# A change to a kernel

A Trainium2 kernel in raw Bass. Each change is traced through the code before it is run; then its result is given, and at the end why.

## The inputs

From the reference program:

~~~python
D_MODEL = 1024
BATCH = 1
SEQ = 256
DEPTH = 1
MEM_LEN = 256
D_MIX = D_MODEL
SSD_DIM = D_MIX // 2
SSD_HEAD_DIM = 64
SSD_HEADS = SSD_DIM // SSD_HEAD_DIM
SSD_GROUPS = 2
SSD_STATE = 64
CONV_K = 4
CHUNK = 128
SB_DIM = D_MIX - SSD_DIM
SB_HEAD_DIM = 64
SB_HEADS = SB_DIM // SB_HEAD_DIM
Q_BLOCK = 128
XA_HEADS = 4
XA_HEAD_DIM = 128
XA_DIM = XA_HEADS * XA_HEAD_DIM
D_FF = 4 * D_MODEL
EPS = 1e-5
GN = SSD_GROUPS * SSD_STATE
CONV_DIM = SSD_DIM + 2 * GN
IN_DIM = SSD_DIM + CONV_DIM + SSD_HEADS + 3 * SB_DIM
DEPTH_2 = 2
N_MIXERS = 2
N_CONV_LAYERS = (DEPTH_2 + N_MIXERS - 1) // N_MIXERS
N_NSA_LAYERS = DEPTH_2 // N_MIXERS
CONV_WIDTH = 31
N_HEADS = 16
HEAD_DIM = 64
N_KV = 4
GROUP = N_HEADS // N_KV
ROT_DIM = HEAD_DIM // 4
ROPE_THETA = 500000.0
CMP_LEN = 32
CMP_STRIDE = 16
CMP_HIDDEN = 256
SEL_LEN = 64
SEL_TOPK = 16
WINDOW = 512
D_FF_2 = 2816
FFN_CONV_WIDTH = 3
EPS_2 = 1e-6
PROJ_SIZES = (N_HEADS * HEAD_DIM,) + (N_KV * HEAD_DIM,) * 6 + (3 * N_HEADS,)
def setup_inputs(seed=0):
    out = dict(first_inputs(seed))
    for name, value in second_inputs(seed + 1).items():
        if name != "x":
            out[name + "_2"] = value
    return out
def setup_inputs(seed=0):
    import zlib
    import numpy as np
    out = dict(_drawn_inputs(seed))
    spreads = {}
    factors = {'conv_b': 3.416,
     'ssd_norm_g': 4.237,
     'sb_norm_g': 4.076,
     'norm_xa_g': 8.0,
     'norm_mem_g': 8.0,
     'norm_ff_g': 3.09,
     'conv_b_pw1_2': 3.88,
     'conv_ln_b_2': 4.075,
     'nsa_q_norm_2': 8.0,
     'nsa_kc_norm_2': 8.0,
     'nsa_ks_norm_2': 8.0,
     'nsa_kw_norm_2': 8.0,
     'nsa_pe_k_2': 8.0,
     'ffn_b_dw_2': 4.377}
    for name, (base, spread) in spreads.items():
        noise = np.random.default_rng([zlib.crc32(name.encode()), seed]).standard_normal(out[name].shape)
        drawn = base * np.exp(spread * noise) if base else spread * noise
        out[name] = __import__('jax').numpy.asarray(drawn.astype(out[name].dtype))
    for name, factor in factors.items():
        out[name] = (out[name] * factor).astype(out[name].dtype)
    return out
~~~

## The kernel

This version passes the check below. Parts that the changes do not touch are left out, as marked.

~~~python
from contextlib import ExitStack
import numpy as np
import concourse.bass as bass
from concourse import mybir
P = 128
T = 256
TT = T // P
D = 1024
KD = D // P
CH = 1024
RAW = 6
SPL = 4
# ... lines 13 to 78 left out
Y_BASE = {"mem": 0, "mixer": 8, "xa": 16, "pw2": 20, "nsa": 28}
SUMMED = ["xa", "ff", "ffn2_0", "ffn2_1"]
def program(nc, x_d, mem_d, stream_d, vec_d, const_d, small_d, out_d):
    stack = ExitStack()
    with stack:
# ... lines 84 to 86 left out
        def sem(name):
            if name not in sems:
                sems[name] = stack.enter_context(nc.semaphore(name))
            return sems[name]
        X = sb("X", [P, KD, T])
        G = sb("G", [P, KD, T])
        GY = sb("GY", [P, KD, T])
        SQ = sb("SQ", [P, KD, T])
        XH, XL = sb("XH", [P, KD, T], F32R), sb("XL", [P, KD, T], F32R)
        YH, YL = sb("YH", [P, KD, T], F32R), sb("YL", [P, KD, T], F32R)
# ... lines 97 to 113 left out
        A = group([("XP", [P, 6, T + 4], F32), ("CV", [P, 6, T], F32), ("XB", [P, 6, T], F32),
                   ("ZT", [P, 4, T], F32), ("QT", [P, 4, T], F32), ("KT", [P, 2, 4, T], F32),
                   ("V", [P, TT, 512], F32), ("MEM", [P, KD, T], F32),
                   ("MK", [P, 4, T], F32), ("MV", [P, TT, 512], F32),
                   ("DTR", [P, TT, 8], F32), ("DT", [P, TT, 8], F32), ("DTE", [P, TT, 8], F32), ("AN", [P, TT, 8], F32),
                   ("EAL", [P, 8], F32), ("ABC", [P, TT, 8, P], F32), ("MM0", [P, 8, P], F32),
# ... lines 120 to 140 left out
        SG, AT, UPAD, CX, CD, MU, DG = (B[n] for n in ("SG", "AT", "UP", "CX", "CD", "MU", "DG"))
        C = group([("GU", [P, 2, T], F32), ("UH", [P, 2, T], F32R), ("UL", [P, 2, T], F32R),
                   ("TA", [P, 2, T], F32), ("AP_", [P, 2, T + 2], F32), ("CA", [P, 2, T], F32),
# ... lines 144 to 158 stand in the diff
        raw_loaded = [sem(f"raw_loaded{i}") for i in range(RAW)]
        w_high, w_low, w_used = sem("w_high"), sem("w_low"), sem("w_used")
        acc_free = sem("acc_free")
        x_ready, xh_ready, xl_ready = sem("x_ready"), sem("xh_ready"), sem("xl_ready")
        gy_ready, yh_ready, yl_ready = sem("gy_ready"), sem("yh_ready"), sem("yl_ready")
        sq_ready, nps_ready, rstd_ready = sem("sq_ready"), sem("nps_ready"), sem("rstd_ready")
        dve_chain, act_chain, pool_chain = sem("dve_chain"), sem("act_chain"), sem("pool_chain")
# ... lines 166 to 171 left out
        def con(name, a=0, b=None):
            w = dict(CONSTS)[name]
            return CON[:, CCOL[name] + a:CCOL[name] + (w if b is None else b)]
# ... lines 175 to 189 left out
        class Chain:
            def __init__(self, eng, sem_):
                self.eng, self.sem, self.base, self.k, self.turn, self.per = eng, sem_, 0, 0, None, 0
            def add(self, ins):
                self.k += 1
                ins.then_inc(self.sem, 1)
                return self.value()
# ... lines 197 to 199 left out
            def link(self, ins):
                self.eng.wait_ge(self.sem, self.add(ins))
# ... lines 202 to 223 left out
        XSTAT = DSX[:, :].rearrange("p (s a t) -> p s a t", s=3, a=2)
# ... lines 225 to 240 left out
        def SEG_P(h):
            return XB[:, 2 * (h % 2):2 * (h % 2) + 2, :]
        def XO(h):
# ... lines 244 to 265 stand in the diff
            return TILE["nsa_ks"] + n if n < 6 else TILE["nsa_q2"] + n - 6
        def pe_nsa(pe, tile, token_major, three, rstd_columns, chunk_ready, acc_ready):
            def head_sums(n):
# ... lines 269 to 272 left out
                pe.matmul(mis[:, 0, 0:w], con("block_ones"), SH[:, n % 2, 0:w], start=True, stop=True,
                          skip_group_check=True).then_inc(sem("hn_ps"), 1)
            def rotate(n):
# ... lines 276 to 278 left out
                x = KN[:, n % 2] if n < 4 else QN[:, n - 4]
                pe.matmul(mis[:, 1, 0:T], con("rope"), x, start=True, stop=True,
# ... lines 281 to 286 left out
            for tt in range(TT):
# ... lines 288 to 326 left out
            def cmp_scores():
# ... lines 328 to 330 left out
                for tt in range(TT):
                    for j in range(8):
                        ins = pe.matmul(big[:, tt, 32 * j:32 * j + P], QN[:, j, tt * P:tt * P + P], KB[:, j // 4, :],
# ... lines 334 to 347 left out
                    compress_out()
            head_sums(NORMED)
            token_major(START["nsa_v"], TILE["nsa_v"], XH, XL, halfway=cmp_scores)
# ... lines 351 to 405 stand in the diff
                for s_ in range(2):
                    for tt in range(TT):
                        ins = pe.transpose(acc[:, 1, s_ * T + tt * P:s_ * T + tt * P + P],
# ... lines 409 to 425 stand in the diff
                act.wait_ge(acc_free, ready)
                act.activation(SH[:, n % 2], QR[:, n % 2], ACT.Square).then_inc(sem("hsq_done"), 1)
            def head_rstd(n):
                act.wait_ge(sem("hn_ps"), n + 1)
                w = T if n < NORMED else 60
                link(act.activation(LH[:, n % 2, 0:w], mis[:, 0, 0:w], ACT.Ln, bias=EPS[:, 1:2], scale=1.0 / 64))
                if n >= 2:
                    act.wait_ge(sem("hqn_done"), n - 1)
                act.activation(RH[:, n % 2, 0:w], LH[:, n % 2, 0:w], ACT.Exp, scale=-0.5).then_inc(sem("hrs_done"), 1)
# ... lines 435 to 437 left out
            for kv in range(2):
# ... lines 439 to 441 left out
                for gp in range(2):
                    src = KCV[64 * gp:64 * gp + 64, 2 * kv:2 * kv + 2, :]
                    dst = CBUF[:, kv].rearrange("p (b a) t -> p b a t", a=2)[:, :, gp, :]
                    act.dma_start(dst[0:64], src).then_inc(sem(f"cbuf_loaded{kv}"), 16)
                    act.dma_start(dst[64:128, :, 0:T - 1], src[:, :, 1:T]).then_inc(sem(f"cbuf_loaded{kv}"), 16)
            def z_high(kv):
                act.wait_ge(sem("zf_done"), kv + 1)
                act.activation(ZH[:, kv], ZF[:, kv], ACT.Copy).then_inc(sem("zh_done"), 1)
            for n in range(NORMED + 1):
# ... lines 451 to 457 left out
                if n == 4:
                    z_high(1)
                    act.wait_ge(sem("gate_done2"), 1)
                    act.activation(GT[:, :, :], GT[:, :, :], ACT.Exp, scale=-1.0).then_inc(sem("gate_exp"), 1)
                if n == 5:
                    sp.to(START["nsa_q2"] + AHEAD)
                    for kv in range(2):
                        act.wait_ge(acc_free, TILE["ck_w1"] + kv + 1)
                        act.activation(HE[0:60, kv], H1T[0:60, kv], ACT.Exp, scale=-1.0).then_inc(sem("h1_exp"), 1)
            act.wait_ge(sem("kc_copied"), 1)
            act.activation(SH[:, NORMED % 2, 0:60], KC[:, :], ACT.Square).then_inc(sem("hsq_done"), 1)
            head_rstd(NORMED)
            sp.to(START["nsa_v"] + 2 + 4)
# ... lines 471 to 506 stand in the diff
                scaled(KCV[:, i], TILE["nsa_kc"] + i, wait=False)
                sp.to(START["nsa_kc"] + i + 1 + AHEAD)
            def normed(n):
                dve.wait_ge(sem("hrs_done"), n + 1)
                x = KN[:, n % 2] if n < 4 else QN[:, n - 4]
                g = vec("ks_g") if n < 2 else vec("kw_g") if n < 4 else GQ8[:, 0:1]
                dve.scalar_tensor_tensor(x, QR[:, n % 2], g, RH[:, n % 2], ALU.mult, ALU.mult).then_inc(sem("hqn_done"), 1)
            def rotated(n):
                x = KN[:, n % 2] if n < 4 else QN[:, n - 4]
                if n >= 6:
                    dve.wait_ge(sem("hp_done"), n - 5)
                dve.wait_ge(sem("hqn_done"), n + 1)
                link(dve.tensor_tensor(T1[:, n % 2], x, con("cos"), ALU.mult))
                dve.wait_ge(sem("rope_ps"), n + 1)
# ... lines 521 to 530 stand in the diff
                for a in range(2):
                    x = CBUF[:, kv, :, 16 * a:16 * a + 240].rearrange("p g (n b two) -> p b g n two", b=8, two=2)[:, :, :, :, 0]
                    v = VEC[:, VCOL[pe_] + 8 * a:VCOL[pe_] + 8 * a + 8].unsqueeze(2).unsqueeze(2).broadcast_to([P, 8, 4, N_CMP])
                    last = ch.add(dve.tensor_tensor(ZF[:, kv, 8 * a:8 * a + 8, :].rearrange("p b (g n) -> p b g n", g=4),
                                                    x, v, ALU.add))
                dve.wait_ge(dve_chain, last)
                dve.sem_inc(sem("zf_done"), 1)
            def z_low(kv):
                dve.wait_ge(sem("zh_done"), kv + 1)
                dve.tensor_tensor(ZL[:, kv], ZF[:, kv], ZH[:, kv].bitcast(F32), ALU.subtract).then_inc(sem("zl_done"), 1)
            def gate_inputs():
                dve.wait_ge(sem("rst_ps"), 2)
                link(dve.tensor_copy(RST[:, :], big[:, 2, 0:2]))
                dve.wait_ge(sem("gate_ps"), 1)
                for tt in range(TT):
                    last = ch.add(dve.tensor_scalar(GT[:, tt], big[:, 3, 64 * tt:64 * tt + 48], RST[:, tt:tt + 1], None,
# ... lines 547 to 553 stand in the diff
            def hidden_tiles():
                for kv in range(2):
                    c, t = START["ck_w1"] + 4 * kv, TILE["ck_w1"] + kv
                    sp.to(c + 4 + AHEAD)
                    used(c + 3)
                    dve.tensor_copy(H1T[0:60, kv], acc[0:60, t % 2, 0:T]).then_inc(acc_free, 1)
            def hidden_turned():
                dve.wait_ge(sem("h1_ps"), 1)
                h1 = big[:, 0, :].rearrange("p (v t n) -> p v t n", v=2, t=2)
                ch.add(dve.tensor_copy(H1[:, :, :], h1[:, 0, :, 0:60]))
                for s_ in range(2):
                    for ht in range(2):
                        o = HREP[:, s_, ht, :].rearrange("p (i e n) -> p i e n", i=4, e=2)[:, :, :, 0:N_CMP]
                        x = h1[:, 1, ht, 30 * s_:30 * s_ + 30].rearrange("p (e n) -> p e n", e=2).unsqueeze(1).broadcast_to(
                            [P, 4, 2, N_CMP])
                        last = ch.add(dve.tensor_copy(o, x))
                dve.wait_ge(dve_chain, last)
                dve.sem_inc(sem("hrep_done"), 1)
            def compressed():
# ... lines 573 to 575 left out
                dve.tensor_tensor(VB[:, :, :], big[:, 1, 0:T].rearrange("p (s d) -> p s d", s=2),
                                  con("v_mask").unsqueeze(1).broadcast_to([P, 2, P]), ALU.mult).then_inc(sem("vb_done"), 1)
            for n in range(NORMED + 2):
# ... lines 579 to 595 left out
                if n == 4:
# ... lines 597 to 599 left out
                    dve.reciprocal(GT[:, :, :], GT[:, :, :]).then_inc(sem("gates"), 1)
# ... lines 601 to 626 left out
            mask = lambda name: con(name).rearrange("p (t n) -> p t n", t=2)[:, :, 0:N_CMP].unsqueeze(2).broadcast_to(
                [P, 2, 16, N_CMP])
            link(dve.tensor_tensor(by_tile, big[:, 0:2, 0:T].rearrange("p t (h n) -> p t h n", h=16)[:, :, :, 0:N_CMP],
                                   mask("cmp_neg"), ALU.add))
            link(dve.tensor_reduce(CM[:, 0, :], s_all, AX, ALU.max))
            link(dve.tensor_tensor(s_all, s_all, CM[:, 0, :].unsqueeze(2).broadcast_to([P, 32, N_CMP]), ALU.subtract))
            dve.sem_inc(sem("sc_in"), 1)
            def compressed_softmax():
                dve.wait_ge(sem("sc_exp"), 1)
                link(dve.tensor_tensor(by_tile, by_tile, mask("cmp_01"), ALU.mult))
                link(dve.tensor_reduce(CM[:, 1, :], s_all, AX, ALU.add))
                link(dve.tensor_scalar(CM[:, 1, :], CM[:, 1, :], 1e-30, None, ALU.max))
                link(dve.reciprocal(CM[:, 2, :], CM[:, 1, :]))
                dve.wait_ge(sem("gates"), 1)
                gate = GT.rearrange("p t (h x) -> p (t h) x", x=3)[:, :, 0]
                link(dve.tensor_tensor(CM[:, 3, :], CM[:, 2, :], gate, ALU.mult))
                dve.tensor_tensor(PC[:, :, 0:N_CMP], s_all, CM[:, 3, :].unsqueeze(2).broadcast_to([P, 32, N_CMP]),
                                  ALU.mult).then_inc(sem("pc_done"), 1)
            sp.to(START["nsa_out"] + AHEAD)
            used(START["nsa_v"] + 3)
# ... lines 647 to 703 stand in the diff
            sp.dma_start(VEC[:], vec_d).then_inc(sem("vec_loaded"), 16)
            for i in range(4):
                if i == 1:
# ... lines 707 to 730 left out
        def _(pe):
# ... lines 732 to 831 left out
            pe.transpose(big[:, 3, 256:384], XB[:, 4, 0:P], con("ident")).then_inc(sem("bt_ps"), 1)
# ... lines 833 to 854 left out
            def scores(h):
                p = h // 2
                if h >= 2:
                    pe.wait_ge(sem("sb_arg"), h - 1)
                z, k = big[:, h % 2, :], KT[:, h % 2, p, :]
                pe.matmul(z[:, 0:T], k[:, 0:P], QT[:, p, :], start=True, stop=True, skip_group_check=True)
                pe.matmul(z[:, T:T + P], k[:, P:T], QT[:, p, P:T], start=False, stop=True,
                          skip_group_check=True).then_inc(sem("sb_z"), 1)
# ... lines 863 to 886 left out
            def outputs(h):
                half, p = slice(64 * (h % 2), 64 * (h % 2) + 64), h // 2
                pe.wait_ge(sem("sb_w"), h + 1)
                if p >= 2:
                    pe.wait_ge(sem("os_done"), p - 1)
                o, w = big[half, 2 + p % 2, 0:T], SBW[:, h % 2, :]
                pe.matmul(o, V[:, 0, 64 * h:64 * h + 64], w[:, 0:T], start=True, stop=False, skip_group_check=True)
                pe.matmul(o[:, P:T], V[:, 1, 64 * h:64 * h + 64], w[:, T:T + P], start=False, stop=True,
                          skip_group_check=True).then_inc(sem("sb_o"), 1)
# ... lines 896 to 928 left out
            def xa_out(h):
                pe.wait_ge(sem("xa_pt"), h + 1)
                if h >= 2:
                    pe.wait_ge(yl_ready, Y_BASE["xa"] + h - 1)
# ... lines 933 to 947 left out
            for i in range(4):
                c = START["xo"] + i
                chunk_ready(c)
                for m in range(2):
                    t = TILE["xo"] + 2 * i + m
                    acc_ready(t)
                    for k in range(4):
                        if i == 0 and m == 0:
                            pe.wait_ge(yl_ready, Y_BASE["xa"] + k + 1)
# ... lines 957 to 1025 left out
            for j in range(KD):
                tile(START["pw2"] + j, TILE["pw2"] + j, YH, YL, base=(yl_ready, Y_BASE["pw2"]) if j == 0 else None)
            def ffn(i):
# ... lines 1029 to 1039 left out
                    cs, ts, us = C0 + 3 * js - 1, T0 + 2 * js, base_u + js
                    step(plus(t, 12, cs), plus(t, 8, ts), plus(t, 4, us), cs, ts, js - 1, js == 1)
                pe.wait_ge(u_low, base_u + UP_TILES)
                c = C0 + 3 * UP_TILES - 1
                wide(c, c % SPL, (UP_TILES - 1) % 2, False, True)
            ffn(0)
            pe_nsa(pe, tile, token_major, three, rstd_columns, chunk_ready, acc_ready)
            for j in range(KD):
                tile(START["nsa_out"] + j, TILE["nsa_out"] + j, YH, YL, base=(yl_ready, Y_BASE["nsa"]) if j == 0 else None)
            ffn(1)
        @block.scalar
        def _(act):
            ch = Chain(act, act_chain)
            link = ch.link
            def high(turn, per, cs):
# ... lines 1055 to 1057 left out
                act.activation(WH[:, cs % SPL], WR[:, cs % RAW], ACT.Copy).then_inc(w_high, 1)
            sp = Splitter(high)
            def prep_one(name, k):
# ... lines 1061 to 1064 left out
                act.activation(XH[:, k], X[:, k], ACT.Copy, scale=gain(name, k)).then_inc(xh_ready, 1)
# ... lines 1066 to 1069 left out
            def rstd(name, out):
                act.wait_ge(nps_ready, NORM[name] + 1)
                e = EPS[:, int(NORM[name] > NORM["final"]):int(NORM[name] > NORM["final"]) + 1]
                link(act.activation(LNV[:, :], mis[:, 0, 0:T], ACT.Ln, bias=e, scale=1.0 / NORM_DIM.get(name, D)))
                act.activation(out[:, :], LNV[:, :], ACT.Exp, scale=-0.5).then_inc(rstd_ready, 1)
            def y_high(stage, k):
                act.wait_ge(gy_ready, GY_BASE[stage] + k + 1)
                act.activation(YH[:, k], GY[:, k], ACT.Copy).then_inc(yh_ready, 1)
# ... lines 1078 to 1104 left out
            act.activation(DTE[:, :, :], DTE[:, :, :], ACT.Ln, bias=1.0).then_inc(sem("dte_done"), 1)
            sp.to(START["mem_k"] + 2 + AHEAD)
            act.wait_ge(sem("ds_in"), 1)
            act.activation(DS[:, :], DS[:, :], ACT.Exp).then_inc(sem("ds_done"), 1)
            act.wait_ge(sem("seg_ps"), 2)
            act.activation(EA[:, :, :], big[:, 2:4, :].rearrange("p a (h l) -> p (a h) l", h=4),
                           ACT.Exp).then_inc(sem("ea_done"), 1)
            for c in range(TT):
                act.wait_ge(sem("seg_done"), 8 * c + 8)
                act.activation(SEG[c], SEG[c], ACT.Exp).then_inc(sem("seg_exp"), 1)
                sp.to(START["mem_k"] + 3 + c + AHEAD)
            def sb_soft(h):
# ... lines 1117 to 1120 left out
                act.activation(e, e, ACT.Ln, bias=1.0).then_inc(sem("sb_ln"), 1)
            def sb_exp(h):
                act.wait_ge(sem("sb_arg"), h + 1)
                w = SBW[:, h % 2, 0:384]
                act.activation(w, w, ACT.Exp).then_inc(sem("sb_we"), 1)
# ... lines 1126 to 1150 left out
            def xa_exp(h):
                act.wait_ge(sem("xa_nm"), h + 1)
                for tt in range(TT):
                    ch.add(act.activation(SEG_P(h)[:, tt, :], big[:, h % 2, tt * T:tt * T + T], ACT.Exp,
                                          bias=XSTAT[:, 0, h % 2, tt:tt + 1], accum_out=XSTAT[:, 1, h % 2, tt:tt + 1]))
                act.wait_ge(act_chain, ch.value())
                act.sem_inc(sem("xa_p"), 1)
            for i in range(XA_HEADS + 3):
# ... lines 1159 to 1162 left out
                if 2 <= i <= XA_HEADS + 1:
                    h = i - 2
                    act.wait_ge(sem("xa_t"), h + 1)
                    act.activation(XPT(h).rearrange("p m t -> p (m t)"), big[:, 2, :],
                                   ACT.Copy).then_inc(sem("xa_pt"), 1)
                if i >= 3:
                    h = i - 3
                    act.wait_ge(sem("xa_o"), h + 1)
                    act.activation(YH[:, h], XO(h), ACT.Copy).then_inc(yh_ready, 1)
# ... lines 1172 to 1176 left out
            def u_split(turn, per, us):
                act.wait_ge(gu_ready, plus(turn, per, us + 1))
                act.activation(UH[:, us % 2], GU[:, us % 2], ACT.Copy).then_inc(u_high, 1)
# ... lines 1180 to 1203 left out
            def conv_out(p):
                act.wait_ge(sem("taps_ps"), p + 1)
                for r in range(2):
                    act.activation(CX[:, 2 * p + r], big[:, 2 * (p % 2) + r, 0:T], ACT.Copy).then_inc(sem("cx_whole"), 1)
# ... lines 1208 to 1210 left out
            for j in range(8):
                sp.to(C0 + 2 * j + 1 + AHEAD)
                act.wait_ge(acc_free, TILE["pw1"] + 2 * j + 1)
                act.activation(SG[:, j % 2], SG[:, j % 2], ACT.Sigmoid,
                               bias=vec("b_pw1", 2 * j)).then_inc(sem("gate_done"), 1)
# ... lines 1216 to 1224 left out
            for k in range(KD):
                act.wait_ge(gy_ready, GY_BASE["pw2"] + k + 1)
                silu = ch.add(act.activation(GY[:, k], GY[:, k], ACT.Silu, bias=vec("ln_b", k), scale=vec("ln_g", k)))
                if k >= 1:
                    act.wait_ge(act_chain, silu - 1)
                    act.activation(YH[:, k - 1], GY[:, k - 1], ACT.Copy).then_inc(yh_ready, 1)
            act.wait_ge(act_chain, silu)
            act.activation(YH[:, KD - 1], GY[:, KD - 1], ACT.Copy).then_inc(yh_ready, 1)
# ... lines 1233 to 1271 left out
        def _(dve):
            ch = Chain(dve, dve_chain)
            link = ch.link
            def low(turn, per, cs):
                dve.wait_ge(w_high, plus(turn, per, cs + 1))
                dve.tensor_tensor(WL[:, cs % SPL], WR[:, cs % RAW], WH[:, cs % SPL].bitcast(F32),
                                  ALU.subtract).then_inc(w_low, 1)
            sp = Splitter(low)
            def x_low(name, k, done=None):
# ... lines 1281 to 1283 left out
                dve.scalar_tensor_tensor(XL[:, k], X[:, k], gain(name, k), XH[:, k].bitcast(F32), ALU.mult,
                                         ALU.subtract).then_inc(xl_ready, 1)
            def used(c, turn=0, per=0):
                dve.wait_ge(w_used, plus(turn, per, c + 1))
            def scaled(out, ts, turn=0, per=0, wait=True):
                dve.tensor_tensor(out, acc[:, ts % 2, 0:T], RS[:, :], ALU.mult).then_inc(acc_free, 1)
                if wait:
                    dve.wait_ge(acc_free, plus(turn, per, ts + 1))
            def add_square(name, k, before=[0]):
# ... lines 1293 to 1295 left out
                if k > 1:
                    dve.wait_ge(dve_chain, before[0])
# ... lines 1298 to 1302 left out
            def residual(ts, k, name):
                dve.tensor_tensor(X[:, k], acc[:, ts % 2, 0:T], X[:, k], ALU.add).then_inc(x_ready, 1)
# ... lines 1305 to 1379 left out
            dve.tensor_copy(ABC.rearrange("p c h l -> p (c h) l"),
                            AN.rearrange("p c h -> p (c h)").unsqueeze(2).broadcast_to([P, 16, P])).then_inc(
                sem("abc_done"), 1)
            def mem_key(j):
                sp.to(START["mem_k"] + j + 1 + AHEAD)
                used(START["mem_k"] + j)
                dve.tensor_copy(MK[:, j], acc[:, (TILE["mem_k"] + j) % 2, 0:T]).then_inc(acc_free, 1)
# ... lines 1387 to 1401 left out
            dve.tensor_tensor(DS[:, :], ACL[:, 2, :], ACL[:, 0, :], ALU.subtract).then_inc(sem("ds_in"), 1)
# ... lines 1403 to 1405 left out
            dve.tensor_tensor(XCD[:, :].rearrange("p (h d) -> p h d", h=8), XC[:, 0].rearrange("p (h d) -> p h d", h=8),
                              DS[:, :].unsqueeze(2).broadcast_to([P, 8, 64]), ALU.mult).then_inc(sem("xcd_done"), 1)
            for c in range(TT):
# ... lines 1409 to 1411 left out
                for h in range(8):
                    dve.tensor_scalar(SEG[c][:, h, :], big[:, 2 * c + h // 4, (h % 4) * P:(h % 4 + 1) * P],
                                      ACL[:, c, h:h + 1], 0.0, ALU.subtract, ALU.min).then_inc(sem("seg_done"), 1)
# ... lines 1415 to 1426 left out
            dve.tensor_copy(ST[:, :], mis[:, 0, 0:256]).then_inc(sem("ce_done"), 1)
# ... lines 1428 to 1451 left out
            for i in range(SB_HEADS + 1):
# ... lines 1453 to 1463 left out
                if i == SB_HEADS:
                    used(START["mem_v"] + 3)
                    for tt in range(TT):
                        dve.tensor_copy(MV[:, tt], acc[:, (TILE["mem_v"] + tt) % 2, :]).then_inc(acc_free, 1)
# ... lines 1468 to 1484 left out
            for i in range(XA_HEADS + 3):
# ... lines 1486 to 1503 left out
                if i >= 3:
                    h = i - 3
                    dve.wait_ge(yh_ready, Y_BASE["xa"] + h + 1)
                    dve.tensor_tensor(YL[:, h], XO(h), YH[:, h].bitcast(F32),
                                      ALU.subtract).then_inc(yl_ready, 1)
# ... lines 1509 to 1545 left out
            def add_wide(c, layer, ready, count=1, norm=None):
                for b in range(4):
# ... lines 1548 to 1552 left out
                    dve.tensor_tensor(x, big[:, b, :], x, ALU.add).then_inc(ready, count)
# ... lines 1554 to 1578 left out
            def gated(j):
                dve.wait_ge(acc_free, TILE["pw1"] + 2 * j + 2)
                dve.wait_ge(sem("gate_done"), j + 1)
                dve.scalar_tensor_tensor(UPAD[:, j, CONV_W - 1:], AT[:, j % 2], vec("b_pw1", 2 * j + 1), SG[:, j % 2],
                                         ALU.add, ALU.mult).then_inc(sem("up_ready"), 1)
            own = CONV_W - PE_TAPS
            tapped = [0, 0]
            def taps(p, first, stop):
                for m in range(first, stop):
# ... lines 1588 to 1597 left out
                    else:
                        dve.wait_ge(dve_chain, tapped[n % 2])
# ... lines 1600 to 1625 left out
            for k in range(KD):
                dve.tensor_tensor(CX[:, k], CX[:, k], MU[:, :], ALU.subtract).then_inc(sem("cx_centred"), 1)
            rstd_done("ln")
            for k in range(KD):
                dve.tensor_tensor(GY[:, k], CX[:, k], RS2[:, :], ALU.mult).then_inc(gy_ready, 1)
            for j in range(KD):
                used(START["pw2"] + j)
                t = TILE["pw2"] + j
                dve.scalar_tensor_tensor(X[:, j], acc[:, t % 2, 0:T], vec("b_pw2", j), X[:, j], ALU.add,
                                         ALU.add).then_inc(x_ready, 1)
                after_residual(j, "ffn2_0")
                sp.to(START["pw2"] + j + 1 + AHEAD)
            def ffn(i):
                C0, T0 = START[f"ffn{i}"], TILE[f"ffn{i}"]
                base_u, base_s = FF_TILES + i * UP_TILES, i * UP_TILES
                def step(turn, js, ca):
# ... lines 1642 to 1654 left out
                    dve.scalar_tensor_tensor(CA[:, s], APD[:, s, 2:2 + T], w(2), CA[:, s], ALU.mult,
                                             ALU.add).then_inc(sem("fconv_done"), 1)
# ... lines 1657 to 1692 left out
        def _(pool):
            def diagonals(j):
                w = VEC[:, VCOL["w_dw"] + CONV_W * j:VCOL["w_dw"] + CONV_W * j + PE_TAPS]
                pool.tensor_tensor(DG[:, j // 2, :, j % 2, :], con("ident2").unsqueeze(1).broadcast_to([P, PE_TAPS, 64]),
                                   w.unsqueeze(2).broadcast_to([P, PE_TAPS, 64]), ALU.mult).then_inc(sem("diagonals"), 1)
# ... lines 1698 to 1701 left out
            def y_low(stage, k):
                pool.wait_ge(yh_ready, Y_BASE[stage] + k + 1)
                pool.tensor_tensor(YL[:, k], GY[:, k], YH[:, k].bitcast(F32), ALU.subtract).then_inc(yl_ready, 1)
            def u_low_part(turn, per, us):
                pool.wait_ge(sem("u_high"), plus(turn, per, us + 1))
                pool.tensor_tensor(UL[:, us % 2], GU[:, us % 2], UH[:, us % 2].bitcast(F32),
                                   ALU.subtract).then_inc(sem("u_low"), 1)
# ... lines 1709 to 1768 left out
def kernel(**inputs):
# ... lines 1770 to 1774 left out
    nsa = np.split(a["nsa_w_in_2"][0], list(np.cumsum([1024] + [256] * 6)), axis=1)
# ... lines 1776 to 1846 left out
~~~

## The check

Each version is built for the chip and then run in the instruction-level simulator with its race detector on. The run must end, and the outputs must be finite and agree with the reference within bounds. A version can fail by a data race, a semaphore race, a deadlock, NaN or inf, wrong values, a read of memory that it has not written, or a refusal by the build. The simulator fills memory that was never written with NaN and refuses most reads of bytes that still belong to an earlier tile.

## Change 1, to the kernel above

~~~diff
--- before.py
+++ after.py
@@ -144,15 +144,15 @@
                    ("SA", [P, 2, T], F32), ("VA", [P, 2, T], F32)])
         GU, UH, UL, TA, APD, CA, SA, VA = (C[n] for n in ("GU", "UH", "UL", "TA", "AP_", "CA", "SA", "VA"))
         E = group([("HS", [P, 6, 2, T], F32),
-                   ("QN", [P, 8, T], F32), ("QP", [P, 8, T], F32), ("KN", [P, 2, T], F32), ("KZ", [P, 2, 4, T], F32),
+                   ("QN", [P, 8, T], F32), ("QP", [P, 8, T], F32), ("KN", [P, 2, T], F32), ("KR", [P, 4, T], F32),
                    ("KCV", [P, 4, T], F32), ("CBUF", [P, 2, 4, T], F32),
-                   ("NV", [P, TT, 512 + 64], F32), ("GT", [P, TT, 48], F32),
+                   ("NV", [P, TT, 512], F32), ("GT", [P, TT, 48], F32),
                    ("ZF", [P, 2, 16, 60], F32),
                    ("H1T", [P, 2, T], F32), ("H1", [P, 2, 60], F32), ("KB", [P, 2, P], F32),
                    ("KC", [P, 60], F32), ("VB", [P, 2, P], F32), ("GQ8", [P, 2], F32),
                    ("CM", [P, 4, 32], F32),
-                   ("RM", [P, 2, 6, 4], F32), ("RM3", [P, 2, 2, 3], F32),
-                   ("IDR", [P, P], F32R), ("NCR", [P, P], F32R)])
+                   ("RM", [P, 3, 2, 4], F32), ("RM3", [P, 3, 2, 3], F32), ("RG", [P, 3, 2, 3], F32),
+                   ("IDR", [P, P], F32R), ("NCR", [P, 2, P], F32R)])
         acc = stack.enter_context(nc.psum_tensor("acc", [P, 2, 512], F32))
         big = stack.enter_context(nc.psum_tensor("big", [P, 4, 512], F32))
         mis = stack.enter_context(nc.psum_tensor("mis", [P, 2, 512], F32))
@@ -244,22 +244,23 @@
             return (big[:, 3, 0:T], mis[:, 1, 0:T])[h % 2]
         def XPT(h):
             return CV[:, 2 * (h % 2):2 * (h % 2) + 2, :]
-        HS, QN, QP, KN, KZ, KCV, CBUF, NV, GT = (E[n] for n in ("HS", "QN", "QP", "KN", "KZ", "KCV", "CBUF", "NV", "GT"))
+        HS, QN, QP, KN, KR, KCV, CBUF, NV, GT = (E[n] for n in ("HS", "QN", "QP", "KN", "KR", "KCV", "CBUF", "NV", "GT"))
         ZF, H1T, H1, KB, KC, VB, GQ8 = (E[n] for n in ("ZF", "H1T", "H1", "KB", "KC", "VB", "GQ8"))
         ZH, ZL = (y.rearrange("p k t -> p (k t)")[:, 0:1920].rearrange("p (s b n) -> p s b n", s=2, b=16)
                   for y in (YH, YL))
-        CM, RM, RM3, IDR, NCR = (E[n] for n in ("CM", "RM", "RM3", "IDR", "NCR"))
+        CM, RM, RM3, RG, IDR, NCR = (E[n] for n in ("CM", "RM", "RM3", "RG", "IDR", "NCR"))
         PCT = H1T
         SC, PC = (GY[:, i:i + 2, :].rearrange("p k (a n) -> p (k a) n", n=16) for i in (0, 2))
         HREP = GY[:, 4:6, :].rearrange("p s (h m) -> p s h m", h=2)
-        OT = GY[:, 6:8, :].rearrange("p s (t f) -> p s t f", t=2)
         HE = GY[:, 6:8, :]
-        OB = KCV[:, 0:2, :].rearrange("p s (b t f) -> p s b t f", b=2, t=2)
         QR, RH, SH, LH, T1, T2 = (HS[:, i] for i in range(6))
-        PP = CBUF.rearrange("p a g t -> p (a g t)")[:, 0:1536].rearrange("p (s b n) -> p s b n", s=2, b=2)
-        PT = HS.rearrange("p a b t -> p (a b t)")[:, 0:1536].rearrange("p (s b n) -> p s b n", s=2, b=2)
+        def PP(i):
+            flat = (CBUF.rearrange("p a g t -> p (a g t)")[:, 0:768], CBUF.rearrange("p a g t -> p (a g t)")[:, 768:1536],
+                    HS.rearrange("p a b t -> p (a b t)")[:, 1536:2304])[i % 3]
+            return flat.rearrange("p (e n) -> p e n", e=2)
+        PT = HS.rearrange("p a b t -> p (a b t)")[:, 0:1536].rearrange("p (s e n) -> p s e n", s=2, e=2)
         NORMED = 12
-        N_HEADS2 = 16
+        STEPS = 16
         def normed_chunk(n):
             return START["nsa_ks"] + n if n < 6 else START["nsa_q2"] + n - 6
         def normed_tile(n):
@@ -351,55 +352,50 @@
             pe.wait_ge(sem("sc_in"), 1)
             pe.wait_ge(sem("consts_rounded"), 1)
             pe.wait_ge(sem("hp_done"), 8)
-            pe.wait_ge(sem("kz_done"), 8)
-            def scores(hh):
-                j, e = hh // 2, hh % 2
-                if hh >= 2:
-                    pe.wait_ge(sem("at_exp"), hh - 1)
-                for br in range(2):
-                    o, k = big[:, 2 * e + br, :], KZ[:, e, 2 * br + j // 4, :]
-                    pe.matmul(o[:, 0:P], QP[:, j, 0:P], k[:, 0:P], start=True, stop=True, skip_group_check=True)
-                    pe.matmul(o[:, P:P + T], QP[:, j, P:T], k, start=False, stop=True, skip_group_check=True)
-                    ins = pe.matmul(o[:, 0:384].rearrange("p (c n) -> p c n", c=3)[:, 0:3:2, :], IDR[:, :],
-                                    NCR[:, :].unsqueeze(1).broadcast_to([P, 2, P]), start=False, stop=True,
-                                    skip_group_check=True)
+            pe.wait_ge(sem("kr_done"), 4)
+            def scores(i):
+                j, br = i // 2, i % 2
+                k = KR[:, 2 * br + j // 4, :]
+                if i >= 2:
+                    pe.wait_ge(sem("at_exp"), i - 1)
+                for q, o, n in ((slice(P, T), 0, T), (slice(0, P), T, P)):
+                    for e in range(2):
+                        h = slice(64 * e, 64 * e + 64)
+                        pe.matmul(big[:, 2 * br + e, o:o + n], QP[h, j, q], k[h, 0:n], start=True, stop=True,
+                                  skip_group_check=True)
+                for e in range(2):
+                    ins = pe.matmul(big[:, 2 * br + e, P:P + T].rearrange("p (c n) -> p c n", c=2), IDR[:, :], NCR[:, :, :],
+                                    start=False, stop=True, skip_group_check=True)
                 ins.then_inc(sem("at_s"), 1)
-            def turn(hh):
-                pe.wait_ge(sem("at_exp"), hh + 1)
-                if hh >= 1:
-                    pe.wait_ge(sem("at_pt_act"), hh)
-                    pe.wait_ge(sem("at_pt_dve"), hh)
-                for br in range(2):
+            def turn(i):
+                pe.wait_ge(sem("at_pn"), i + 1)
+                if i >= 1:
+                    pe.wait_ge(sem("at_pt_act"), i)
+                    pe.wait_ge(sem("at_pt_dve"), i)
+                for e in range(2):
                     for b in range(3):
-                        ins = pe.transpose(mis[:, br, b * P:b * P + P], PP[:, hh % 2, br, b * P:b * P + P], con("ident"))
+                        c = (b + 1) % 3
+                        ins = pe.transpose(mis[:, e, c * P:c * P + P], PP(i)[:, e, b * P:b * P + P], con("ident"))
                 ins.then_inc(sem("at_t"), 1)
-            def outputs(hh):
-                g = 2 * (hh // 8) + hh % 2
-                pe.wait_ge(sem("at_pt_act"), hh + 1)
-                pe.wait_ge(sem("at_pt_dve"), hh + 1)
-                if hh >= 1:
-                    pe.wait_ge(sem("at_scaled"), hh)
-                for br in range(2):
-                    for tt in range(TT):
-                        for m in range(tt + 1):
-                            b = tt + m
-                            ins = pe.matmul(acc[:, 0, (2 * br + tt) * P:(2 * br + tt) * P + P],
-                                            PT[:, hh % 2, br, b * P:b * P + P],
-                                            NV[:, m, 128 * g + 64 * br:128 * g + 64 * br + P], start=m == 0, stop=m == tt,
-                                            skip_group_check=True)
+            def outputs(i):
+                j, br = i // 2, i % 2
+                o = acc[:, j % 2, 0:T]
+                if br == 0:
+                    q = slice(32 * (j % 4), 32 * (j % 4) + 32)
+                    if j == 0:
+                        pe.wait_ge(sem("pct_done"), 1)
+                    if j >= 2:
+                        pe.wait_ge(yl_ready, Y_BASE["nsa"] + j - 1)
+                    pe.matmul(o, VB[q, j // 4, :], PCT[q, j // 4, :], start=True, stop=False, skip_group_check=True)
+                pe.wait_ge(sem("at_pt_act"), i + 1)
+                pe.wait_ge(sem("at_pt_dve"), i + 1)
+                for m in range(2):
+                    for e in range(2):
+                        v = 128 * (2 * (j // 4) + e) + 64 * br
+                        ins = pe.matmul(o[64 * e:64 * e + 64, m * P:T], NV[:, m, v:v + 64],
+                                        PT[:, i % 2, e, m * T:m * P + T], start=False, stop=br == 1 and m == 1,
+                                        skip_group_check=True)
                 ins.then_inc(sem("at_o"), 1)
-            def pair(j):
-                o, q = acc[:, 1, 0:T], slice(32 * (j % 4), 32 * (j % 4) + 32)
-                if j == 0:
-                    pe.wait_ge(sem("pct_done"), 1)
-                else:
-                    pe.wait_ge(yl_ready, Y_BASE["nsa"] + j)
-                pe.matmul(o, VB[q, j // 4, :], PCT[q, j // 4, :], start=True, stop=False, skip_group_check=True)
-                pe.wait_ge(sem("at_ot"), 2 * j + 2)
-                for tt in range(TT):
-                    ins = pe.matmul(o[:, tt * P:tt * P + P], OT[:, j % 2, tt, :], con("ident"), start=False, stop=tt == 1,
-                                    skip_group_check=True)
-                ins.then_inc(sem("at_pair"), 1)
             def turn_compressed():
                 pe.wait_ge(acc_free, TILE["nsa_out"])
                 pe.wait_ge(sem("pc_done"), 1)
@@ -409,17 +405,15 @@
                                            PC.rearrange("p (t j) n -> p t (j n)", t=2)[:, tt, s_ * P:s_ * P + P],
                                            con("ident"))
                 ins.then_inc(sem("pct_ps"), 1)
-            for i in range(N_HEADS2 + 3):
-                if i < N_HEADS2:
+            for i in range(STEPS + 3):
+                if i < STEPS:
                     scores(i)
-                if 1 <= i <= N_HEADS2:
-                    turn(i - 1)
                 if i == 1:
                     turn_compressed()
-                if 2 <= i <= N_HEADS2 + 1:
-                    outputs(i - 2)
-                if i >= 4 and i % 2 == 0:
-                    pair((i - 4) // 2)
+                if 2 <= i <= STEPS + 1:
+                    turn(i - 2)
+                if i >= 3:
+                    outputs(i - 3)
         def act_nsa(act, ch, sp, rstd):
             link = ch.link
             def square(n, ready):
@@ -471,36 +465,37 @@
             act.wait_ge(sem("sc_in"), 1)
             act.activation(SC[:, :, 0:N_CMP], SC[:, :, 0:N_CMP], ACT.Exp).then_inc(sem("sc_exp"), 1)
             sp.to(START["nsa_out"] + AHEAD)
-            for i in range(N_HEADS2 + 3):
-                if 1 <= i <= N_HEADS2:
-                    act.wait_ge(sem("at_t"), i)
+            for i in range(STEPS + 4):
+                if i < STEPS:
+                    act.wait_ge(sem("at_nm"), i + 1)
                     if i >= 3:
-                        act.wait_ge(sem("at_o"), i - 2)
-                    act.activation(PT[:, (i - 1) % 2, 0, :], mis[:, 0, 0:384], ACT.Copy).then_inc(sem("at_pt_act"), 1)
-                if i < N_HEADS2:
-                    act.wait_ge(sem("at_nm"), i + 1)
-                    if i >= 2:
-                        act.wait_ge(sem("at_t"), i - 1)
-                    for br in range(2):
-                        for tt, (a, b) in enumerate(((0, P), (P, P + T))):
-                            ins = act.activation(PP[:, i % 2, br, a:b], big[:, 2 * (i % 2) + br, a:b], ACT.Exp,
-                                                 bias=RM3[:, i % 2, br, tt:tt + 1],
-                                                 accum_out=RM[:, i % 2, 0, 2 * br + tt:2 * br + tt + 1])
-                            if (br, tt) != (1, 1):
+                        act.wait_ge(sem("at_t"), i - 2)
+                    for e in range(2):
+                        for tt, (a, b) in ((1, (0, T)), (0, (T, P + T))):
+                            ins = act.activation(PP(i)[:, e, a:b], big[:, 2 * (i % 2) + e, a:b], ACT.Exp,
+                                                 bias=RM3[:, i % 3, e, 2 - 2 * tt:3 - 2 * tt],
+                                                 accum_out=RM[:, i % 3, 0, 2 * e + tt:2 * e + tt + 1])
+                            if (e, tt) != (1, 0):
                                 ch.add(ins)
                     ins.then_inc(sem("at_exp"), 1)
                 if i == 1:
                     act.wait_ge(sem("pct_ps"), 1)
                     act.activation(PCT.rearrange("p s t -> p (s t)"), acc[:, 1, :], ACT.Copy).then_inc(sem("pct_done"), 1)
-                if i >= 4 and i % 2 == 0:
-                    j = (i - 4) // 2
-                    act.wait_ge(sem("at_pair"), j + 1)
-                    act.activation(YH[:, j], acc[:, 1, 0:T], ACT.Copy).then_inc(yh_ready, 1)
+                if 2 <= i <= STEPS + 1:
+                    act.wait_ge(sem("at_t"), i - 1)
+                    if i >= 4:
+                        act.wait_ge(sem("at_o"), i - 3)
+                    act.activation(PT[:, i % 2, 0, :], mis[:, 0, 0:384], ACT.Copy).then_inc(sem("at_pt_act"), 1)
+                if i >= 5 and i % 2 == 1:
+                    j = (i - 5) // 2
+                    act.wait_ge(sem("at_o"), 2 * j + 2)
+                    act.activation(YH[:, j], acc[:, j % 2, 0:T], ACT.Copy).then_inc(yh_ready, 1)
         def dve_nsa(dve, ch, sp, used, scaled, rstd_done):
             link = ch.link
             link(dve.tensor_scalar(GQ8[:, 0:1], vec("q_g"), 0.125, None, ALU.mult))
             link(dve.tensor_copy(IDR[:, :], con("ident")))
-            dve.tensor_copy(NCR[:, :], con("neg_causal")).then_inc(sem("consts_rounded"), 1)
+            dve.tensor_copy(NCR[:, :, :], con("neg_causal").unsqueeze(1).broadcast_to([P, 2, P])).then_inc(
+                sem("consts_rounded"), 1)
             rstd_done("mix2_1")
             for i in range(4):
                 used(START["nsa_kc"] + i)
@@ -521,10 +516,7 @@
                 dve.tensor_tensor(T2[:, n % 2], mis[:, 1, 0:T], con("sin"), ALU.mult).then_inc(sem("hrot_read"), 1)
                 if n < 4:
                     dve.wait_ge(sem("hrot_read"), n + 1)
-                    dve.wait_ge(sem("kz_zero"), 1)
-                    for e in range(2):
-                        h = slice(64 * e, 64 * e + 64)
-                        dve.tensor_tensor(KZ[h, e, n], T1[h, n % 2], T2[h, n % 2], ALU.add).then_inc(sem("kz_done"), 1)
+                    dve.tensor_tensor(KR[:, n], T1[:, n % 2], T2[:, n % 2], ALU.add).then_inc(sem("kr_done"), 1)
             def positions(kv):
                 dve.wait_ge(sem(f"cbuf_loaded{kv}"), 64)
                 pe_ = "pe_k" if kv == 0 else "pe_v"
@@ -547,7 +539,6 @@
                                                     ALU.mult))
                 dve.wait_ge(dve_chain, last)
                 dve.sem_inc(sem("gate_done2"), 1)
-                link(dve.memset(NV[:, :, 512:576], 0.0))
                 link(dve.memset(KB[:, :, :], 0.0))
                 link(dve.memset(HREP[:, :, :, :], 0.0))
                 link(dve.memset(PC[:, :, :], 0.0))
@@ -647,57 +638,43 @@
             for tt in range(TT):
                 dve.tensor_scalar(NV[:, tt, 0:512], acc[:, (TILE["nsa_v"] + tt) % 2, :], RST[:, tt:tt + 1], None,
                                   ALU.mult).then_inc(acc_free, 1)
-            for i in range(N_HEADS2 + 3):
-                if i < N_HEADS2:
+            for i in range(STEPS + 4):
+                if i < STEPS:
                     dve.wait_ge(sem("at_s"), i + 1)
-                    m = RM3[:, i % 2]
-                    if i >= 2:
-                        dve.wait_ge(sem("at_exp"), i - 1)
-                    link(dve.tensor_reduce(m.rearrange("p b c -> p (b c)"),
-                                           big[:, 2 * (i % 2):2 * (i % 2) + 2, 0:384].rearrange("p b (c n) -> p b c n", c=3),
+                    m = RM3[:, i % 3]
+                    link(dve.tensor_reduce(m.rearrange("p e c -> p (e c)"),
+                                           big[:, 2 * (i % 2):2 * (i % 2) + 2, 0:384].rearrange("p e (c n) -> p e c n", c=3),
                                            AX, ALU.max, negate=True))
-                    dve.tensor_tensor(m[:, :, 1:2], m[:, :, 1:2], m[:, :, 2:3], ALU.min).then_inc(sem("at_nm"), 1)
+                    dve.tensor_tensor(m[:, :, 0:1], m[:, :, 0:1], m[:, :, 1:2], ALU.min).then_inc(sem("at_nm"), 1)
                 if i == 0:
                     compressed_softmax()
-                if 1 <= i <= N_HEADS2:
-                    hh = i - 1
-                    r = RM[:, hh % 2]
-                    dve.wait_ge(sem("at_exp"), i)
-                    inverse = ch.add(dve.reciprocal(r[:, 1, :], r[:, 0, :]))
-                    dve.wait_ge(sem("at_t"), i)
-                    if i >= 3:
-                        dve.wait_ge(sem("at_o"), i - 2)
-                    dve.tensor_copy(PT[:, hh % 2, 1, :], mis[:, 1, 0:384]).then_inc(sem("at_pt_dve"), 1)
-                    dve.wait_ge(dve_chain, inverse)
-                    scales = ch.add(dve.tensor_tensor(r[:, 2, :].rearrange("p (b t) -> p b t", b=2),
-                                                      r[:, 1, :].rearrange("p (b t) -> p b t", b=2),
-                                                      GT[:, :, 3 * hh + 1:3 * hh + 3].rearrange("p t b -> p b t"), ALU.mult))
-                if 2 <= i <= N_HEADS2 + 1:
-                    hh = i - 2
-                    ob = OB[:, hh % 2]
-                    dve.wait_ge(sem("at_o"), hh + 1)
-                    if i > N_HEADS2:
-                        dve.wait_ge(dve_chain, scales)
-                    dve.tensor_tensor(ob.rearrange("p b t f -> p (b t) f"),
-                                      acc[:, 0, :].rearrange("p (a f) -> p a f", a=4)[:, :, 0:64],
-                                      RM[:, hh % 2, 2, :].unsqueeze(2).broadcast_to([P, 4, 64]),
-                                      ALU.mult).then_inc(sem("at_scaled"), 1)
-                if i >= 4 and i % 2 == 0:
-                    j = (i - 4) // 2
+                if 2 <= i <= STEPS + 1:
+                    dve.wait_ge(sem("at_t"), i - 1)
+                    if i >= 4:
+                        dve.wait_ge(sem("at_o"), i - 3)
+                    dve.tensor_copy(PT[:, i % 2, 1, :], mis[:, 1, 0:384]).then_inc(sem("at_pt_dve"), 1)
+                if i < STEPS:
+                    j, br, r, g = i // 2, i % 2, RM[:, i % 3], RG[:, i % 3]
+                    dve.wait_ge(sem("at_exp"), i + 1)
+                    link(dve.reciprocal(r[:, 1, :], r[:, 0, :]))
+                    gate = GT.rearrange("p t (h x) -> p h t x", x=3)[:, 2 * j:2 * j + 2, :, 1 + br]
+                    inverse = r[:, 1, :].rearrange("p (e t) -> p e t", e=2)
+                    for c, tt in ((0, 1), (1, 1), (2, 0)):
+                        ins = dve.tensor_tensor(g[:, :, c:c + 1], inverse[:, :, tt:tt + 1], gate[:, :, tt:tt + 1], ALU.mult)
+                    ins.then_inc(sem("at_rg"), 1)
+                if i >= 5 and i % 2 == 1:
+                    j = (i - 5) // 2
                     dve.wait_ge(yh_ready, Y_BASE["nsa"] + j + 1)
-                    dve.tensor_tensor(YL[:, j], acc[:, 1, 0:T], YH[:, j].bitcast(F32), ALU.subtract).then_inc(yl_ready, 1)
-                if 2 <= i <= N_HEADS2 + 1:
-                    e, j = hh % 2, hh // 2
-                    if j >= 2:
-                        dve.wait_ge(sem("at_pair"), j - 1)
-                    dve.wait_ge(sem("at_scaled"), hh + 1)
-                    dve.tensor_tensor(OT[:, j % 2, :, 64 * e:64 * e + 64], ob[:, 0], ob[:, 1],
-                                      ALU.add).then_inc(sem("at_ot"), 1)
+                    dve.tensor_tensor(YL[:, j], acc[:, j % 2, 0:T], YH[:, j].bitcast(F32), ALU.subtract).then_inc(yl_ready, 1)
         def pool_nsa(pool):
-            pool.memset(KZ[:, :, :, :], 0.0).then_inc(sem("kz_zero"), 1)
             for n in range(4, NORMED):
                 pool.wait_ge(sem("hrot_read"), n + 1)
                 pool.tensor_tensor(QP[:, n - 4], T1[:, n % 2], T2[:, n % 2], ALU.add).then_inc(sem("hp_done"), 1)
+            for i in range(STEPS):
+                pool.wait_ge(sem("at_rg"), i + 1)
+                x = PP(i).rearrange("p e (c n) -> p (e c) n", c=3)
+                pool.tensor_tensor(x, x, RG[:, i % 3].rearrange("p e c -> p (e c)").unsqueeze(2).broadcast_to([P, 6, P]),
+                                   ALU.mult).then_inc(sem("at_pn"), 1)
         block = stack.enter_context(nc.Block())
         @block.sync
         def _(sp):
~~~

### Trace

1. Hunks in order.
- Allocation: KZ becomes KR [P,4,T]; NV loses 64 columns; RM, RM3 and new RG have three slots; NCR is [P,2,P].
- Aliases: OT and OB go; PP(i) has three slots (CBUF 0:768, CBUF 768:1536, HS 1536:2304); PT is indexed by e.
- PE: a step is (pair j, branch br). Scores go to banks `2 * br + e` of big, turns to mis, outputs to acc bank `j % 2`; `pair` goes.
- PE loop: turn lags scores by 2, outputs by 3.
- ACT: three-slot exp, PT copy after it, YH from `acc[:, j % 2]`.
- DVE: NCR doubled, KR written, NV memset gone, new RG and `at_rg`.
- Pool: KZ memset gone; normalises PP in place, `at_pn`.

2. Space. KZ frees 1024 fp32 per partition and NV 128. NCR adds 128, and the small tiles add tens. The group shrinks.

3. Do the PP(2) bytes still belong to someone? HS 1536:2304 is LH (1536:2048) plus T1[:,0] (2048:2304). The first write is ACT's exp of step 2, behind `at_nm` 3, hence `at_s`, hence PE's `wait_ge(sem("hp_done"), 8)`. That is after Pool's last T1 read. LH's last reader is ACT's own earlier `head_rstd`, whose `hrs_done` DVE waits for before `sc_in`, and ACT waits `sc_in` before the step loop. Closed.

4. KR. `KR[:, n] = T1 + T2` for n<4 increments `kr_done` once each, and PE waits 4. T1 was linked, T2 waited by `hrot_read`. All 128 partitions are written before PE reads `k[h, 0:n]`. The removed `kz_zero` wait protected only KZ's zeros. Nothing is left uncovered.

5. Scores, step 0 (j=0, br=0). For e=0, bank 0 receives in order:
   (a) q=128:256, `big[:, 0, 0:256]`, `start=True`;
   (b) q=0:128, `big[:, 0, 256:384]`, `start=True`;
   (c) the mask, `big[:, 0, P:P + T]`, columns 128:384, `start=False`.
   Does (b) disturb (a)? The Trainium skill's PSUM page says a first matmul clears the written bits of the whole 2 KiB bank in every quadrant it writes, whichever columns it names, and leaves the data. (b) writes M=128 partitions, so all four quadrants lose their bits in columns 0:256; then bits 256:384 are set.

6. Effect on (c). Columns 256:384 have the bit set, so the mask adds: query block 0 is right. Columns 128:256 have it clear, so the matmul overwrites: q·k for query block 1 against key block 1 is lost and only the `neg_causal` value remains. Columns 0:128 keep their scores because no later matmul touches them. Bank 1 (e=1) gets the same sequence, since the e loop is inside the range loop. The removed code gave its second range `start=False`; the stick-breaking `scores(h)` does likewise. Steps 8 and 15 repeat the fault in banks 0-3, so all 16 heads and both branches have it.

7. Is the result finite? Unmasked entries become whatever `neg_causal` holds there, presumably 0 (the constant's contents are left out), and masked ones stay the mask value. The maximum over 0:256 includes real scores of block 0, so exp arguments are at most 0 and the sum is at least 1. No NaN. Size: the q and k norm gains are scaled by 8.0 each, so true scores are far from uniform. Rows 128..255 get wrong softmax weights in both branches, which goes through `nsa_out` into X.

8. PSUM reuse of big. `scores(i)` waits `at_exp` i-1, so exp of step i-2 in the same banks is finished; that exp came after `at_nm`, hence after DVE's reduction. Step 2: `at_exp` 1. Step 15: 14. No unordered access.

9. Three-slot reuse. ACT at i=3 waits `at_t` 1: step 0 has been transposed out of PP(0), which follows Pool's `at_pn`. RM3 slot 0 is rewritten at i=3 after DVE waited `at_exp` 3 at i=2. RG slot 0 at i=3 follows `at_t` 2, so Pool's read of step 0 is over. RM is rewritten by ACT after `at_nm` 4, which follows DVE's linked reciprocal. Only the last of three RG writes increments; the VectorE queue is strict FIFO, and whether the detector takes that as completion order is not shown by the printed lines. The preceding reciprocal is linked, so their inputs are ready.

10. Turn and PT. Blocks b=0,1,2 go to c=1,2,0: PT holds (q0,k0), (q1,k0), (q1,k1). `m * T:m * P + T` gives 0:256 for m=0, 256:384 for m=1, into o columns 0:256 and 128:256: right. `turn(1)` waits `at_pt_act` 1 and `at_pt_dve` 1 before rewriting mis. PT slot 0 is rewritten at i=4 after `at_o` 1.

11. Outputs. VB opens acc bank j%2 with `start=True` over 128 partitions, and all later matmuls are `start=False` in that bank, so this bank is used properly. j=1 uses bank 1 after `outputs(0)` waited `pct_done`, so PCT was copied out. j=2 waits `yl_ready` base+1, which follows ACT's YH read.

12. Biases and gates. Negated maxima c=0,1 combine into index 0; tt=1 uses `2 - 2 * tt` = 0, tt=0 uses 2. RG takes tt=1 for c=0,1 and tt=0 for c=2. These match the columns. Pool's operands are all in SBUF.

13. Deadlock? At i=2 PE's `turn(0)` needs `at_pn` 1, from Pool after `at_rg` 1, from DVE trip 0 after `at_exp` 1. DVE trip 0 needs `sc_exp`, issued by ACT before its loop. ACT trip 1 waits `pct_ps`, after `pc_done` from DVE trip 0. The tail: ACT i=19 waits `at_o` 16, given by PE i=18; DVE i=19 follows YH. The chain drains.

14. Weighing: the second `start=True` in each score bank is certain on every schedule. It discards the diagonal scores of the second query block, silently and finitely. The FIFO reliance in the RG writes is only possible trouble. The expected outcome is a run that ends with finite outputs that disagree with the reference.

Verdict before the run: it gives wrong values (chance of passing: 4 in 100).

### Result

The version failed with a data race.

~~~text
PsumBankConflict: PSUM bank conflict (core 0): PE WRITE(acc) and the earlier Activation READ(acc) both use PSUM bank 0, partitions 0-31, and nothing orders them: the earlier instruction is Activation instruction #708 and engine PE is only synchronized with Activation instructions through #707.
Prior Instruction I-7798 : ACT Activation wait:S[at_o]>=14 out=[dt.float32r@YH_set+1536:[[2048, 128], [1, 256]]] in=[dt.float32@acc_set:[[1024, 128], [1, 256]], 0, 1, 0] func=ActivationFunctionType.Copy  update:S[yh_ready]++1
Current Instruction I-5344 :  PE Matmult wait:S[yl_ready]>=29 out=[dt.float32@acc_set:[[1024, 128], [1, 256]]] in=[dt.float32r@YH_set:[[2048, 128], [1, 256]], dt.float32r@WH_set:[[4096, 128], [1, 128]]] start_tensor_calc=True stop_tensor_calc=False tile_size=(128, 128) tile_position=(0, 0) 
~~~

## Trying a fix

ACT #708, which waits `at_o` 14 and writes `YH_set+1536`, is j=6 of `act.activation(YH[:, j], acc[:, j % 2, 0:T], ...)`: it reads bank 0. PE's write waits `yl_ready` 29, so it is the first matmul of the first `nsa_out` tile. The change made pairs alternate acc banks; before, they used bank 1 only. `outputs(14)` waited `yl_ready` 28+6=34, hence only for pairs 0 to 5. A repair must make PE wait 28+7=35 before bank 0; that covers DVE's YL read too. The tile's own k=7 wait covers pair 7 before bank 1. Placing it after `pe_nsa` leaves the steps untouched. Hidden behind it stands the fault of steps 5 and 6: the second score range's `start=True` clears the first range's bits, so it needs `start=False`.

~~~diff
--- before.py
+++ after.py
@@ -362,5 +362,5 @@
                     for e in range(2):
                         h = slice(64 * e, 64 * e + 64)
-                        pe.matmul(big[:, 2 * br + e, o:o + n], QP[h, j, q], k[h, 0:n], start=True, stop=True,
+                        pe.matmul(big[:, 2 * br + e, o:o + n], QP[h, j, q], k[h, 0:n], start=o == 0, stop=True,
                                   skip_group_check=True)
                 for e in range(2):
@@ -1022,4 +1022,5 @@
             ffn(0)
             pe_nsa(pe, tile, token_major, three, rstd_columns, chunk_ready, acc_ready)
+            pe.wait_ge(yl_ready, Y_BASE["nsa"] + KD - 1)
             for j in range(KD):
                 tile(START["nsa_out"] + j, TILE["nsa_out"] + j, YH, YL, base=(yl_ready, Y_BASE["nsa"]) if j == 0 else None)
~~~

Count 35 follows both reads of pair 6, and they need only `at_o` 14, already issued, so no cycle arises. In each score bank only the range at column 0 now starts: columns 256:384 find clear bits and overwrite, then the mask adds over 128:384. No space changes. The remaining risk is a later conflict or value error that the race concealed; the layouts of PT, RG and the outputs agree on recount. Chance of passing: 88 in 100.

The patched version passed the check.

The patched version passed the check and was not run on a chip. The wait cures the race and gives up no part of the change; its place could equally be the end of `pe_nsa`. Neither hunk was run alone, so no run shows that the `start=o == 0` hunk was needed; it rests on the rule for clearing written bits. The reads do not need "only `at_o` 14": ACT also waits `at_t` 16, DVE `yh_ready` 35. The tile's "own k=7 wait" is a guess at left-out lines.

## Why change 1 failed

The rule is that any two accesses by different engines to one PSUM bank and quadrant must be ordered. Here the first TensorE write of `nsa_out` must come after the last reads of bank 0 by ACT and DVE. Before the change, `at_scaled` and `at_ot` gave that order for bank 0, since only DVE read the branch outputs there, and the pairs stayed in bank 1.

The chip is exposed too. The Trainium skill's PSUM page says a TensorE write and a ScalarE read in one bank and quadrant at once raise an error and spoil the read; a write that lands before either read also replaces the attention output.

The trace in hindsight. Step 11 stopped at "j=2 waits `yl_ready` base+1" and never reached the last trip or the next user of `acc`. Step 1 recorded that "`pair` goes" without listing its waits. `pair(7)` waited for `yl_ready` base+7 and `at_ot` 16; the latter follows DVE's last read of bank 0, which settled that bank before `nsa_out`. Step 13 showed that the tail drains, not that it is ordered. Step 2 miscounted without consequence: RM and RM3 held 48 + 12 = 60 values per partition, and RM, RM3 and RG hold 24 + 18 + 18 = 60, so the small tiles add nothing.

Steps 5 and 6 named a separate fault, which the skill's rule on clearing written bits supports. The patched version does not have it, but no run showed its wrong values. Step 14 ranked it first, although values are compared only after a run ends and the race stops the run earlier.

To carry over. When a PSUM bank's last phase changes from one reader scheme to another, list the waits of the removed block and follow the bank past the loop to its next user on any engine. A wait for a count covers only what comes before the increment that reaches it: `yl_ready` 34 covers pairs 0 to 5, and pair 6 needs 35.
